# A change to a kernel

A Trainium2 kernel in raw Bass. Each change is traced through the code before it is run; then its result is given, and at the end why.

## The inputs

From the reference program:

~~~python
D_MODEL = 1024
BATCH = 1
SEQ = 1024
DEPTH = 1
DEC_BATCH = 1
DEC_SEQ = 64
PAST_LEN = 2048
CHUNK = 64
D_RNN = 1024
N_RNN_HEADS = 16
RNN_BLOCK = D_RNN // N_RNN_HEADS
CONV_W = 4
LRU_C = 8.0
N_HEADS = 16
HEAD_DIM = 64
D_ATTN = N_HEADS * HEAD_DIM
Q_BLOCK = 128
N_GROUPS = 4
EXPERTS_PER_GROUP = 8
N_EXPERTS = N_GROUPS * EXPERTS_PER_GROUP
TOP_K = 2
D_EXPERT = 512
MOE_BLOCK = 128
EPS = 1e-6
NEG_INF = -1e30
D_IN = 2 * D_RNN + 3 * D_ATTN + N_HEADS + 2 * D_MODEL
SPLIT_POINTS = (D_RNN, 2 * D_RNN, 2 * D_RNN + D_ATTN, 2 * D_RNN + 2 * D_ATTN, 2 * D_RNN + 3 * D_ATTN,
                2 * D_RNN + 3 * D_ATTN + N_HEADS, 2 * D_RNN + 3 * D_ATTN + N_HEADS + D_MODEL)
kernel_name = "hawk_fox_hier_moe_stream_step"
~~~

The reference program's inputs, by name, type and shape:

~~~text
x_prompt: float32 [1, 1024, 1024]
x_sample: float32 [1, 64, 1024]
cache_k: float32 [1, 1, 2048, 16, 64]
cache_v: float32 [1, 1, 2048, 16, 64]
cache_logf: float32 [1, 1, 2048, 16]
state_conv: float32 [1, 1, 3, 1024]
state_rglru: float32 [1, 1, 1024]
norm1_g: float32 [1, 1024]
w_in: float32 [1, 1024, 7184]
conv_w: float32 [1, 4, 1024]
conv_b: float32 [1, 1024]
w_a: float32 [1, 16, 64, 64]
b_a: float32 [1, 1024]
w_x: float32 [1, 16, 64, 64]
b_x: float32 [1, 1024]
lru_lambda: float32 [1, 1024]
b_f: float32 [1, 16]
q_norm_g: float32 [1, 64]
k_norm_g: float32 [1, 64]
w_rnn_out: float32 [1, 1024, 1024]
w_attn_out: float32 [1, 1024, 1024]
w_o: float32 [1, 1024, 1024]
norm2_g: float32 [1, 1024]
w_route_group: float32 [1, 1024, 4]
b_route_group: float32 [1, 4]
w_route_expert: float32 [1, 1024, 32]
b_route_expert: float32 [1, 32]
w_gate_e: float32 [1, 32, 1024, 512]
w_up_e: float32 [1, 32, 1024, 512]
w_down_e: float32 [1, 32, 512, 1024]
~~~

## The kernel

This version passes the check below. Parts that the changes do not touch are left out, as marked.

~~~python
import concourse.bass as bass
from concourse import mybir
from contextlib import ExitStack
F32 = mybir.dt.float32
F32R = mybir.dt.float32r
BF16 = mybir.dt.bfloat16
I32 = mybir.dt.int32
U32 = mybir.dt.uint32
ALU = mybir.AluOpType
ACT = mybir.ActivationFunctionType
X_AXIS = mybir.AxisListType.X
P = 128
D = 1024
KT = D // P
T_PROMPT, T_SAMPLE, PAST = 1024, 64, 2048
# ... lines 16 to 20 left out
BANK = 512
# ... lines 22 to 25 left out
HEADS, HD = 16, 64
# ... lines 27 to 29 left out
GROUPS, PER_GROUP = 4, 8
EXPERTS = GROUPS * PER_GROUP
F_EXP = 512
FT = F_EXP // P
TOP_K = 2
CAP = 96
OVER_MAX = TOP_K * T_ALL // CAP
BLOCKS_MAX = (EXPERTS + OVER_MAX + 1) // 2 * 2
SLOTS = BLOCKS_MAX * CAP
# ... lines 39 to 47 left out
class Chain:
    def __init__(self, eng, sem, base=0):
        self.eng, self.sem, self.base, self.n = eng, sem, base, 0
    def __call__(self, ins, tell=None):
# ... lines 52 to 54 left out
        if tell is not None:
# ... lines 56 to 58 left out
def alone(eng, g):
    eng.sem_inc(g.apart, 1)
# ... lines 61 to 67 left out
def log1p_steps(nc, chain, out, z, s, s2, acc):
    v = nc.vector
    chain(v.tensor_scalar(s, z, 2.0, None, ALU.add))
# ... lines 71 to 73 left out
    chain(v.tensor_scalar(acc, s2, 1.0 / 17.0, 1.0 / 15.0, ALU.mult, ALU.add))
    for k in (13, 11, 9, 7, 5, 3, 1):
        chain(v.tensor_tensor(acc, acc, s2, ALU.mult))
        chain(v.tensor_scalar(acc, acc, 1.0 / k, None, ALU.add))
    chain(v.scalar_tensor_tensor(out, acc, 2.0, s, ALU.mult, ALU.mult))
LOG1P_STEPS = 5 + 14 + 1
def normalize(nc, g):
    with ExitStack() as ctx:
        sb = lambda name, shape, dt=F32: ctx.enter_context(nc.sbuf_tensor(name, shape, dt))
# ... lines 83 to 100 left out
        with nc.Block() as block:
# ... lines 102 to 117 left out
            def _(act):
                def round_tile(t):
                    act.wait_ge(xT_taken, t + 1)
                    nc.scalar.copy(g.xh[:, :, t * P:(t + 1) * P], scaled[:, t % 2, :, :]).then_inc(xh_ready, 1)
# ... lines 122 to 136 left out
            def _(pool):
# ... lines 138 to 144 left out
                chain(nc.gpsimd.affine_select(out=g.before[:, :], in_=g.ones[:, :], compare_op=ALU.is_gt, fill=0.0,
# ... lines 146 to 166 left out
            def _(dve):
# ... lines 168 to 178 left out
                for t in range(NT):
                    dve.wait_ge(sq_ready, t + 1)
                    chain(nc.vector.tensor_scalar(rstd[:, t:t + 1], ss[:, t:t + 1], 1.0 / D, EPS, ALU.mult, ALU.add))
# ... lines 182 to 193 left out
def forget_gates(nc, g):
    with ExitStack() as ctx:
        sb = lambda name, shape, dt=F32: ctx.enter_context(nc.sbuf_tensor(name, shape, dt))
# ... lines 197 to 215 left out
        with nc.Block() as block:
# ... lines 217 to 264 left out
            def _(act):
                act.wait_ge(f_loaded, 48)
                nc.scalar.copy(wf_parts[0][:, :, :], w_f[:, :, :]).then_inc(wf_rounded, 1)
                act.wait_ge(fT_ready, 1)
                nc.scalar.copy(f_T[:, :], new_ps[:, 0:T_PAD]).then_inc(fT_taken, 1)
                for n in range(3):
                    act.wait_ge(g.w_loaded[n], 16)
                    nc.scalar.copy(g.w_parts[0][:, :, n * P:(n + 1) * P], g.w_raw[n % 2][:, :, :]).then_inc(g.w_rounded, 1)
                act.wait_ge(e_asked, 1)
                nc.scalar.activation(e[:, :], e[:, :], ACT.Exp).then_inc(e_ready, 1)
                nc.scalar.copy(c_parts[:, 2, :], ones_row[:, 0:T_PROMPT]).then_inc(c_split, 1)
                act.wait_ge(sums_ready, 1)
                nc.scalar.copy(c_parts[:, 0, :], neg_c_p[:, :]).then_inc(c_split, 1)
                nc.scalar.copy(cs_parts[:, 0, :], neg_c_s[:, :]).then_inc(c_split, 1)
            @block.vector
            def _(dve):
# ... lines 281 to 286 left out
                chain(v.tensor_tensor(z[:, 0:F].rearrange("p (t h) -> p t h", h=HEADS),
                                      f_ps[:, 0:F].rearrange("p (t h) -> p t h", h=HEADS),
                                      b_f[:, :].unsqueeze(1).to_broadcast([P, NT, HEADS]), ALU.add))
# ... lines 290 to 308 left out
def recurrent(nc, g):
    GATE_UNITS = 2 * len(CHUNKS)
    Y_CLEARS = 3
    Y_ROWS = (SLOTS - (EXPERTS - 1) * CAP) // (KT * Y_CLEARS)
    assert Y_ROWS <= P and Y_ROWS * Y_CLEARS * KT == SLOTS - (EXPERTS - 1) * CAP
    with ExitStack() as ctx:
        sb = lambda name, shape, dt=F32: ctx.enter_context(nc.sbuf_tensor(name, shape, dt))
# ... lines 316 to 321 left out
        H = CONV_W - 1
# ... lines 323 to 342 left out
        with nc.Block() as block:
# ... lines 344 to 380 left out
            def _(pool):
                nc.gpsimd.memset(zrows[:, :], 0.0).then_inc(zrows_ready, 1)
                pool.wait_ge(zrows_ready, 1)
                with pool.Fori(0, KT) as c:
                    pool.wait_ge(ux_ready, c + 1)
                    alone(pool, g)
                    for j in range(Y_CLEARS):
                        pool.dma_start(g.slot_y[bass.ds(c * (Y_CLEARS * Y_ROWS) + ((EXPERTS - 1) * CAP + j * Y_ROWS), Y_ROWS), :],
# ... lines 389 to 427 left out
            def _(act):
                def round_x(c):
                    act.wait_ge(x_loaded, c * 16 + 16)
                    nc.scalar.copy(wx_split[0][:, :, :], w_x[:, :, :]).then_inc(x_rounded, 1)
                def round_g(c):
                    act.wait_ge(g_loaded, c * 16 + 16)
                    nc.scalar.copy(wg_split[0][:, :, :], w_g[:, :, :]).then_inc(g_rounded, 1)
                def step(c, more):
# ... lines 436 to 438 left out
                    chain(nc.scalar.copy(conv_in[:, H:H + 2 * THIRD].rearrange("p (j t) -> p j t", t=THIRD), ux_ps[:, 0:2, 0:THIRD]))
                    chain(nc.scalar.copy(conv_in[:, H + 2 * THIRD:H + T_PROMPT], ux_ps[:, 2, 0:T_PROMPT - 2 * THIRD]))
                    chain(nc.scalar.copy(conv_in[:, 2 * H + T_PROMPT:], ux_ps[:, 2, T_PROMPT - 2 * THIRD:T_ALL - 2 * THIRD]))
                    for j in range(H):
                        at = H + T_PROMPT + j
                        chain(nc.scalar.copy(conv_in[:, at:at + 1], vec(V_HIST + j)), conv_ready if j == H - 1 else None)
                    if more:
                        round_x(c + 1)
                    else:
                        act.wait_ge(g.gate_loaded, KT * 16 + 16)
                        nc.scalar.copy(wx_split[0][:, :, :], w_x[:, :, :]).then_inc(g.gate_rounded, 1)
# ... lines 450 to 477 left out
            def _(dve):
# ... lines 479 to 489 left out
                def step(c, more):
# ... lines 491 to 494 left out
                    for dst, n, src in parts:
                        chain(v.tensor_scalar(u_sb[:, dst:dst + n], conv_in[:, src + H:src + H + n], vec(V_CONV + H),
                                              vec(V_CONVB), ALU.mult, ALU.add))
                    for j in range(H):
                        for dst, n, src in parts:
                            chain(v.scalar_tensor_tensor(u_sb[:, dst:dst + n], conv_in[:, src + j:src + j + n],
                                                         vec(V_CONV + j), u_sb[:, dst:dst + n], ALU.mult, ALU.add))
# ... lines 502 to 513 left out
                    chain(v.scalar_tensor_tensor(v_sb[:, :], v_sb[:, :], 1.0, th_sb[:, :], ALU.add, ALU.mult), var_ready)
# ... lines 515 to 518 left out
                    chain(v.tensor_tensor_scan(h_sb[:, 0:T_PROMPT], a_sb[:, 0:T_PROMPT], i_sb[:, 0:T_PROMPT], 0.0,
                                               ALU.mult, ALU.add))
                    chain(v.tensor_tensor_scan(h_sb[:, T_PROMPT:T_ALL], a_sb[:, T_PROMPT:T_ALL], i_sb[:, T_PROMPT:T_ALL],
                                               vec(V_H0), ALU.mult, ALU.add))
                    for n, at in enumerate((T_PROMPT - 1, T_ALL - 1)):
                        chain(v.tensor_copy(tails[:, 2 * H + n, bass.ds(c, 1)], h_sb[:, at:at + 1]))
# ... lines 525 to 537 left out
def project(nc, g, sems, call, branch, w_out, gate_col, add, tag):
    with ExitStack() as ctx:
        sb = lambda name, shape, dt=F32: ctx.enter_context(nc.sbuf_tensor(tag + name, shape, dt))
# ... lines 541 to 549 left out
        before = call * KT
# ... lines 551 to 556 left out
        with nc.Block() as block:
            @block.sync
            def _(sp):
# ... lines 560 to 565 left out
                for k in range(KT):
                    if k == 2 * (1 - call):
                        sp.wait_ge(g_split, before + 1)
                        load_p(0)
                    sp.dma_start(b_raw[:, k, :], branch[k]).then_inc(b_loaded[load_of(k)], 16)
                with sp.Fori(0, KT - 1) as c:
                    sp.wait_ge(p_split, before + c + 1)
                    alone(sp, g)
                    load_g(c + 1)
                    sp.wait_ge(g_split, before + c + 2)
# ... lines 576 to 581 left out
            def _(pe):
# ... lines 583 to 591 left out
                def gate(c):
                    pe.wait_ge(g_split, before + c + 1)
                    pe.wait_ge(sig_ready, before + c + 1)
                    one_product(gate_ps, wg_split, (g.xh, g.xl)).then_inc(gate_ready, 1)
                def proj(c):
                    pe.wait_ge(p_split, before + c + 1)
                    pe.wait_ge(proj_taken, before + c + 1)
                    for k in range(KT):
                        pe.wait_ge(b_split, before + k + 1)
# ... lines 601 to 611 left out
            def _(act):
                def round_g(c):
                    act.wait_ge(g_loaded, (before + c) * 16 + 16)
                    nc.scalar.copy(wg_split[0][:, :, :], w_raw[:, :, :]).then_inc(g_rounded, 1)
                def round_p(c):
                    act.wait_ge(p_loaded, (before + c) * 16 + 16)
                    nc.scalar.copy(wp_split[0][:, :, :], w_raw[:, :, :]).then_inc(p_rounded, 1)
                def step(c, more):
                    act.wait_ge(gate_ready, before + c + 1)
                    act.wait_ge(b_split, before + KT)
                    act.wait_ge(proj_taken, before + c + 1)
                    nc.scalar.activation(thirds(sig[:, :]), gate_ps[:, :, 0:THIRD], ACT.Sigmoid).then_inc(sig_ready, 1)
                    if more:
                        round_g(c + 1)
                        act.wait_ge(proj_ready, before + c + 1)
                        round_p(c + 1)
                    elif call == 0:
                        act.wait_ge(g.x_loaded, 16)
                        nc.scalar.copy(wg_split[0][:, :, :], w_raw[:, :, :]).then_inc(g.x_rounded, 1)
                if call == 0:
                    round_g(0)
                for k in range(KT):
# ... lines 634 to 636 left out
                    nc.scalar.copy(b_parts[0][:, k, :], b_raw[:, k, :]).then_inc(b_rounded, 1)
# ... lines 638 to 641 left out
            def _(dve):
                v = nc.vector
                def rest_g(c):
                    dve.wait_ge(g_rounded, before + c + 1)
                    v.tensor_tensor(wg_split[1][:, :, :], w_raw[:, :, :], wg_split[0][:, :, :], ALU.subtract).then_inc(g_split, 1)
                def rest_p(c):
                    dve.wait_ge(p_rounded, before + c + 1)
                    v.tensor_tensor(wp_split[1][:, :, :], w_raw[:, :, :], wp_split[0][:, :, :], ALU.subtract).then_inc(p_split, 1)
                V_STEPS = 2 if add else 1
                def step(c, more):
# ... lines 652 to 657 left out
                    dve.wait_ge(proj_ready, before + c + 1)
                    dve.wait_ge(sig_ready, before + c + 2)
                    m = g.mT[:, bass.ds(c, 1), 0:T_WIDE].rearrange("p o t -> p (o t)")
                    if add:
                        chain(v.tensor_tensor(thirds(sig[:, :]), thirds(sig[:, :]), proj_ps[:, :, 0:THIRD], ALU.mult))
                        chain(v.tensor_tensor(m, m, sig[:, :], ALU.add), proj_taken)
# ... lines 664 to 670 left out
                for k in range(KT):
                    if k == 2 * (1 - call):
                        rest_p(0)
                    dve.wait_ge(b_rounded, before + k + 1)
# ... lines 675 to 678 left out
def attend(nc, g):
# ... lines 680 to 724 left out
    with ExitStack() as ctx:
        sb = lambda name, shape, dt=F32: ctx.enter_context(nc.sbuf_tensor(name, shape, dt))
# ... lines 727 to 733 left out
        high = sb("qk_high", [P, 2, 2, T_PROMPT], F32R)
        cross = sb("qk_cross", [P, 2, 2, T_PROMPT], F32R)
        q_s, k_s = sb("q_s", [P, P]), sb("k_s", [P, T_SAMPLE])
        which, c_past, c_tail = sb("which", [4, P], F32R), sb("c_past", [4, PAST], F32R), sb("c_tail", [4, T_SAMPLE], F32R)
# ... lines 738 to 769 left out
        high_ready, cross_ready, copy_ready = ([sem(f"{n}_ready{h}") for h in range(2)] for n in ("high", "cross", "copy"))
# ... lines 771 to 778 left out
        with nc.Block() as block:
# ... lines 780 to 837 left out
            def _(pool):
                po = nc.gpsimd
                def load_c(p, h):
                    pool.dma_start(high[HD:HD + 3, h, 1, :], g.c_rows[bass.ds(p * 2 + h, 1)].rearrange("o r t -> (o r) t"))\
                        .then_inc(c_loaded[h], 16)
                def load_c_stream(p):
                    for r in range(2):
                        src = g.c_stream[r, bass.ds(p * 2, 2), :]
                        pool.dma_start(c_past[2 * r:2 * r + 2, :], src[:, 0:PAST]).then_inc(cs_loaded, 16)
                        pool.dma_start(c_tail[2 * r:2 * r + 2, :], src[:, PAST:]).then_inc(cs_loaded, 16)
# ... lines 848 to 860 left out
                def copy_high(p, h, c):
# ... lines 862 to 864 left out
                    po.tensor_copy(cross[0:HD, h, 0, cols], high[0:HD, h, 0, cols]).then_inc(copy_ready[h], 1)
# ... lines 866 to 872 left out
                pool.dma_start(g.which[:, :].rearrange("r c -> (r c)").unsqueeze(0), high[0:1, 1, 1, 0:BANK]).then_inc(which_stored, 16)
# ... lines 874 to 925 left out
            def _(pe):
# ... lines 927 to 945 left out
                def max_chunk(n):
# ... lines 947 to 950 left out
                    last = te.matmul(max_ps[:, 0:w], high[0:HD + 2, h, 0, t * P:(t + 1) * P], high[0:HD + 2, h, 1, c0:c0 + w],
# ... lines 952 to 977 left out
                def step(i, ahead):
# ... lines 979 to 984 left out
                    def score(s):
# ... lines 986 to 1000 left out
                        te.matmul(out[:, 0:q1 - q0], high[0:HD + 3, h, 1, j * P:(j + 1) * P], high[0:HD + 3, h, 0, q0:q1],
# ... lines 1002 to 1140 left out
            def _(act):
                sc = nc.scalar
                def take_tile(p, t, acc, first=False):
                    act.wait_ge(qkv_ready, p * NT + t + 1)
                    alone(act, g)
                    sc.copy(v_next[:, t, :], acc[:, 2 * P:QKV]).then_inc(tile_taken, 1)
                    sc.copy(qk_sb[:, t, :, :], acc[:, 0:2 * P].rearrange("p (n d) -> p n d", n=4)).then_inc(tile_taken, 1)
# ... lines 1148 to 1152 left out
                    sc.activation(squares[:, :, :], qk_sb[:, t, :, :], ACT.Square).then_inc(squared, 1)
                def round_w(p, n):
                    act.wait_ge(w_loaded[n], p * 16 + 16)
                    alone(act, g)
                    sc.copy(w_parts[0][:, :, n * P:(n + 1) * P], w_raw[n % 2][:, :, :]).then_inc(w_rounded, 1)
                def root(p, half):
# ... lines 1159 to 1161 left out
                    sc.activation(rstd[:, t0:t1, :], rstd[:, t0:t1, :], ACT.Sqrt).then_inc(rstd_ready, 1)
                def take_qk(h, b, bank):
                    cols = slice(2 * b * P, (2 * b + 2) * P)
                    by_z = turn_ps[0:HD, bank, :].rearrange("p (n z c) -> p z n c", n=2, z=2)
                    sc.copy(high[0:HD, h, :, cols].rearrange("p z (n c) -> p z n c", n=2), by_z).then_inc(chain_a, 1)
                    sc.copy(cross[HD:P, h, 1, cols].rearrange("p (n c) -> p n c", n=2), by_z[:, 1, :, :]).then_inc(high_ready[h], 1)
                def take_rows(u, bank):
                    h, c = UNITS[u]
                    sc.copy(high[HD:HD + 3, h, 0, c * BANK:(c + 1) * BANK], turn_ps[HD:HD + 3, bank, :]).then_inc(rows_ready, 1)
                act.wait_ge(chain_g, 10)
                sc.copy(high[0:1, 1, 1, 0:BANK], out_T[0:1, 0:BANK]).then_inc(ones_ready, 1)
                for h in range(2):
                    ones = sc.copy(high[HD:HD + 3, h, 0, :].rearrange("p (t c) -> p t c", c=P),
# ... lines 1175 to 1195 left out
                def step(i, ahead, more):
                    use = TURNS if ahead else TURNS_LAST
                    def exp(s):
# ... lines 1199 to 1204 left out
                        sc.activation(probsT[s % 2][:, 0:q1 - q0], st_ps[s % 2][:, 0:q1 - q0], ACT.Exp).then_inc(exp_ready, 1)
# ... lines 1206 to 1210 left out
                    def fill(item):
# ... lines 1212 to 1220 left out
                        elif what == "qs":
                            bank = await_turn(item)
                            for h in range(2):
                                sc.copy(q_s[rows_of(h), rows_of(h)], turn_ps[rows_of(h), bank, 0:HD]).then_inc(chain_a, 1)
                            sc.copy(k_s[:, :], turn_ps[:, bank, P:P + T_SAMPLE]).then_inc(qs_ready, 1)
# ... lines 1226 to 1228 left out
                        elif what == "past":
                            bank = await_turn(item)
                            sc.copy(kT_past[:, n * BANK:(n + 1) * BANK], turn_ps[:, bank, :]).then_inc(turn_taken[bank], 1)
                        elif what == "ss":
# ... lines 1233 to 1236 left out
                            sc.activation(probs_s[n][:, 0:w], turn_ps[:, bank, 0:w], ACT.Exp, bias=neg_max[:, n:n + 1],
# ... lines 1238 to 1241 left out
                        elif what == "root":
                            root(i + 1, n)
                            sc.activation(warm[:, n:n + 1], g.ident[:, 0:1], ACT.Exp).then_inc(chain_a, 1)
                        elif what == "w" and more:
                            round_w(i + 2, n)
                        elif what == "sp":
                            bank = await_turn(item)
                            rows, w = (P, BANK) if n < TAIL else (T_SAMPLE, P)
                            sc.copy(turned_s[n][0:rows, 0:w], turn_ps[0:rows, bank, 0:w]).then_inc(sp_ready, 1)
# ... lines 1251 to 1253 left out
                            if n == TAIL:
                                act.wait_ge(scale_asked, i + 1)
                                alone(act, g)
                                sc.activation(scale[:, :], neg_max[:, 0:NP], ACT.Exp, bias=neg_max[:, NP:NP + 1], scale=-1.0)\
                                    .then_inc(scale_ready, 1)
                    x = 0
                    sc.activation(warm[:, 2:3], g.ident[:, 0:1], ACT.Exp).then_inc(chain_a, 1)
# ... lines 1261 to 1287 left out
            def _(dve):
# ... lines 1289 to 1306 left out
                def mean(chain, p, half):
# ... lines 1308 to 1310 left out
                    chain(v.tensor_scalar(rstd[:, t0:t1, :], rstd[:, t0:t1, :], 1.0 / HD, EPS, ALU.mult, ALU.add))
# ... lines 1312 to 1319 left out
                def take_cross(p, h, b, bank):
# ... lines 1321 to 1325 left out
                    for z in range(2):
                        into = slice(HD, P) if z == 0 else slice(0, HD)
                        v.tensor_tensor(halves(cross[into, h, z, cols]), by_z[:, z, :, :], halves(high[0:HD, h, z, cols]),
                                        ALU.subtract).then_inc(cross_ready[h], 1)
                def maximum(i, n):
                    u, t, c0 = MAXES[n]
                    w = min(BANK, (t + 1) * P - c0)
                    taken = n if i is None else max_count(i, n)
# ... lines 1334 to 1360 left out
                def step(i, ahead):
                    use = TURNS if ahead else TURNS_LAST
                    chain = Chain(dve, chain_v, i * V_STEPS + V_FIRST)
                    def take_out(n):
# ... lines 1365 to 1374 left out
                        into = out_T[mine, c * BANK + n0:c * BANK + n1]
                        chain(v.reciprocal(into, out_ps[u % 2][other, n0:n1]))
                        chain(v.tensor_tensor(into, out_ps[u % 2][mine, n0:n1], into, ALU.mult), out_taken if q == OUTS - 1 else None)
# ... lines 1378 to 1382 left out
                    def fill(item):
# ... lines 1384 to 1413 left out
                        elif what == "sum":
# ... lines 1415 to 1421 left out
                            for c in range(1, NP):
                                chain(v.scalar_tensor_tensor(o_s, o_part[:, c, :], scale[:, c:c + 1], o_s, ALU.mult, ALU.add),
# ... lines 1424 to 1447 left out
class RouteTables:
    def __init__(self, nc, ctx):
        OVER = BLOCKS_MAX - EXPERTS
        sb = lambda name, shape, dt=F32: ctx.enter_context(nc.sbuf_tensor("t_" + name, shape, dt))
        self.bias = sb("bias", [P, GROUPS + EXPERTS])
        self.counting, self.numbers = sb("counting_i", [P, CAP], I32), sb("numbers_i", [P, NT], I32)
# ... lines 1454 to 1456 left out
        self.ones_e = sb("ones_e", [P, EXPERTS])
def merge(nc, g, x1, xn2, logits, tables):
    R = GROUPS + EXPERTS
    with ExitStack() as ctx:
        sb = lambda name, shape, dt=F32: ctx.enter_context(nc.sbuf_tensor("m_" + name, shape, dt))
# ... lines 1462 to 1468 left out
        turned_sb = [raw[:, 0, :].rearrange("p (k t) -> p k t", k=KT) for raw in w_raw]
# ... lines 1470 to 1485 left out
        with nc.Block() as block:
            @block.sync
            def _(sp):
# ... lines 1489 to 1496 left out
                sp.dma_start(tables.bias[:, GROUPS:], row(g.b_route_expert[0]).to_broadcast([P, EXPERTS])).then_inc(r_loaded, 16)
# ... lines 1498 to 1556 left out
            def _(act):
                sc = nc.scalar
                chain = Chain(act, chain_a)
                def take(t):
# ... lines 1561 to 1563 left out
                    chain(sc.copy(turned_sb[t % 2][:, :, :], turn_ps[:, :, :]), turn_taken)
                def round_m(t):
                    if t >= 2:
                        act.wait_ge(prod_ready, t - 1)
                    sc.copy(m_parts[t % 2][0][:, :, 0:rows(t)], g.mT[:, :, t * P:t * P + rows(t)]).then_inc(m_rounded, 1)
                round_m(0)
                for n in range(W_PARTS):
                    act.wait_ge(w_loaded[n % 2], 16 * (n // 2 + 1))
                    sc.copy(w_o[0][:, ks_of(n), :], w_raw[n % 2][:, :, :]).then_inc(w_rounded, 1)
                round_m(1)
                for t in range(NT):
# ... lines 1575 to 1579 left out
                    chain(sc.activation(xn2[:, t, :], x1[:, t, :], ACT.Square, accum_out=ss[:, t:t + 1]), sq_ready)
                    act.wait_ge(mean_ready, t + 1)
                    chain(sc.activation(ss[:, t:t + 1], ss[:, t:t + 1], ACT.Sqrt), rstd_ready)
                    take(t)
            @block.vector
            def _(dve):
# ... lines 1586 to 1600 left out
                chain(v.tensor_scalar(tables.down4[:, :], tables.ramp[:, 0:GROUPS], -1.0, float(GROUPS), ALU.mult, ALU.add))
                chain(v.tensor_scalar(tables.down8[:, :], tables.ramp[:, 0:PER_GROUP], -1.0, float(PER_GROUP), ALU.mult, ALU.add))
                chain(v.tensor_scalar(tables.steps[:, :], tables.ramp[:, 1:BLOCKS_MAX - EXPERTS + 1], float(CAP), None, ALU.mult))
                for t in range(NT):
                    dve.wait_ge(prod_ready, t + 1)
                    n = rows(t)
                    chain(v.tensor_tensor(x1[0:n, t, :], x1[0:n, t, :], prod[0:n, t % 2, :], ALU.add), x1_ready)
# ... lines 1608 to 1610 left out
                    chain(v.tensor_scalar(ss[:, t:t + 1], ss[:, t:t + 1], 1.0 / D, EPS, ALU.mult, ALU.add))
# ... lines 1612 to 1617 left out
                chain(v.tensor_tensor(logits[:, :, :], logits[:, :, :], tables.bias[:, :].unsqueeze(1).to_broadcast([P, NT, R]), ALU.add))
def route(nc, g, w, s, tables, logits, gates, slots, passes, expert_of, tokens):
    OVER = BLOCKS_MAX - EXPERTS
    WIDE = tokens.shape[1]
    with ExitStack() as ctx:
        sb = lambda name, shape, dt=F32: ctx.enter_context(nc.sbuf_tensor("q_" + name, shape, dt))
        ramp, number, steps, ones_e = tables.ramp, tables.number, tables.steps, tables.ones_e
        down4, down8 = tables.down4, tables.down8
        resume, after_or_at = sb("resume", [P, EXPERTS, NT]), sb("after_or_at", [P, P])
# ... lines 1627 to 1634 left out
        both, run = sb("both", [P, EXPERTS, NT]), sb("run", [P, EXPERTS, NT])
        weighed = sb("weighed", [P, NT, EXPERTS])
        over, over_end, over_start = sb("over", [P, EXPERTS]), sb("over_end", [P, EXPERTS]), sb("over_start", [P, EXPERTS])
        compared = sb("compared", [P, EXPERTS, OVER])
        rank, expert, start, times, block_of, slot_f = (sb(n, [P, TOP_K, NT]) for n in
                                                        ("rank", "expert", "start", "times", "block_of", "slot_f"))
        ge = sb("ge", [P, TOP_K * NT, OVER])
        pass_cmp, pass_sum = sb("pass_cmp", [1, OVER // 2]), sb("pass_sum", [1, 1])
        table_f = sb("table_f", [1, BLOCKS_MAX])
# ... lines 1644 to 1649 left out
        W = NT * EXPERTS
        with nc.Block() as block:
            @block.sync
            def _(sp):
                for c in range(PIECES):
                    w.load(sp, g, c, 0)
# ... lines 1656 to 1664 left out
            def _(act):
# ... lines 1666 to 1669 left out
                for c in range(RING):
                    act.wait_ge(w.loaded[c], 16)
                    nc.scalar.copy(s.w_hi[c][:, :], w.raw[c][:, :]).then_inc(s.wh_ready, 1)
            @block.tensor
            def _(pe):
# ... lines 1675 to 1678 left out
                nc.tensor.matmul(counts_ps[:, 1, 0:EXPERTS], g.ones[:, :], run[:, :, NT - 1], start=True, stop=True).then_inc(counts_ready, 1)
# ... lines 1680 to 1685 left out
            def _(dve):
                v, chain = nc.vector, Chain(dve, chain_v)
                tt, ts = v.tensor_tensor, v.tensor_scalar
                wide = lambda ap: ap.unsqueeze(1).to_broadcast([P, NT, EXPERTS])
# ... lines 1690 to 1694 left out
                chain(tt(after_or_at[:, :], g.before[:, :], g.ones[:, :], ALU.subtract))
# ... lines 1696 to 1704 left out
                chain(v.scalar_tensor_tensor(wide8[:, :, :], pick[0][:, :, :], NEG, inner[:, :, :], ALU.mult, ALU.add))
# ... lines 1706 to 1712 left out
                chain(tt(both[:, :, :].rearrange("p e t -> p t e"), flat[0], flat[1], ALU.add))
# ... lines 1714 to 1716 left out
                chain(v.tensor_tensor_scan(whole(run[:, :, :]), whole(resume[:, :, :]), whole(both[:, :, :]), 0.0,
                                           ALU.mult, ALU.add), both_ready)
                chain(tt(s3[:, :], s3[:, :], s1[:, :], ALU.subtract), exp_asked)
                for n in range(TOP_K):
                    chain(tt(weighed[:, :, :], flat[n], wide(ramp[:, 0:EXPERTS]), ALU.mult))
                    chain(v.reduce_sum(expert[:, n, :], weighed[:, :, :], axis=X_AXIS))
                dve.wait_ge(counts_ready, 1)
                ranks = counts_ps[:, 0, 0:W].rearrange("p (e t) -> p t e", t=NT)
                chain(tt(compared[:, :, :], counts_ps[:, 1, 0:EXPERTS].unsqueeze(2).to_broadcast([P, EXPERTS, OVER]),
                         steps[:, :].unsqueeze(1).to_broadcast([P, EXPERTS, OVER]), ALU.is_gt))
                chain(v.reduce_sum(over[:, :], compared[:, :, :], axis=X_AXIS))
                chain(v.tensor_tensor_scan(over_end[:, :], ones_e[:, :], over[:, :], 0.0, ALU.mult, ALU.add))
# ... lines 1729 to 1737 left out
                chain(v.scalar_tensor_tensor(two(rank), two(times), -float(CAP), two(rank), ALU.mult, ALU.add))
                chain(tt(two(block_of), two(start), two(times), ALU.add))
                chain(tt(two(block_of), two(block_of), two(expert), ALU.subtract))
                chain(ts(two(block_of), two(block_of), float(EXPERTS - 1), None, ALU.add))
                chain(ts(two(slot_f), two(times), 1.0, None, ALU.min))
                chain(tt(two(block_of), two(block_of), two(slot_f), ALU.mult))
                chain(tt(two(block_of), two(block_of), two(expert), ALU.add))
                both_of = number_of[:, :, :, :].rearrange("p s t b -> p (s t) b")
                chain(tt(row_of[:, :, :], two(rank).unsqueeze(2).to_broadcast([P, TOP_K * NT, CAP]),
                         ramp[:, :].unsqueeze(1).to_broadcast([P, TOP_K * NT, CAP]), ALU.is_equal))
                chain(tt(both_of, two(block_of).unsqueeze(2).to_broadcast([P, TOP_K * NT, WIDE]),
                         ramp[:, 0:WIDE].unsqueeze(1).to_broadcast([P, TOP_K * NT, WIDE]), ALU.is_equal))
                for n in range(TOP_K):
                    chain(tt(number_of[:, n, :, :], number_of[:, n, :, :].bitcast(F32),
                             number[:, :].unsqueeze(2).to_broadcast([P, NT, WIDE]), ALU.mult),
                          rows_ready if n == TOP_K - 1 else None)
                chain(v.scalar_tensor_tensor(two(slot_f), two(block_of), float(CAP), two(rank), ALU.mult, ALU.add))
                chain(v.tensor_copy(slots[:, :, :], slot_f[:, :, :]))
                dve.wait_ge(exp_ready, 2)
                chain(v.reduce_sum(s4[:, :], wide4[:, :, :], axis=X_AXIS))
                chain(v.reciprocal(s4[:, :], s4[:, :]))
                chain(ts(s1[:, :], s3[:, :], 1.0, None, ALU.add))
                chain(v.reciprocal(s1[:, :], s1[:, :]))
                dve.wait_ge(tokens_ready, 1)
                chain(v.tensor_copy(s.token[:, :], tokens_ps[:, 0:1]), first_ready)
                chain(v.tensor_copy(tokens[:, :], tokens_ps[:, :]))
                chain(ts(pass_cmp[:, :], ramp[0:1, 0:OVER // 2], 2.0, None, ALU.mult))
                chain(tt(pass_cmp[:, :], over_end[0:1, EXPERTS - 1:EXPERTS].to_broadcast([1, OVER // 2]), pass_cmp[:, :], ALU.is_gt))
                chain(v.reduce_sum(pass_sum[:, :], pass_cmp[:, :], axis=X_AXIS))
                chain(ts(passes[:, :], pass_sum[:, :], float(EXPERTS // 2), None, ALU.add))
                chain(v.tensor_copy(table_f[:, 0:EXPERTS], ramp[0:1, 0:EXPERTS]))
                by_block = compared[0:1, :, :].rearrange("p e o -> p (e o)").rearrange("p (o e) -> p o e", e=EXPERTS)
                chain(tt(by_block, over_end[0:1, :].unsqueeze(1).to_broadcast([1, OVER, EXPERTS]),
                         ramp[0:1, 0:OVER].unsqueeze(2).to_broadcast([1, OVER, EXPERTS]), ALU.is_le))
                chain(v.reduce_sum(table_f[:, EXPERTS:], by_block, axis=X_AXIS))
                chain(ts(table_f[:, :], table_f[:, :], float(EXPERTS - 1), None, ALU.min))
                chain(v.tensor_copy(expert_of[:, :], table_f[:, :]))
                chain(tt(gates[:, 0, :], s1[:, :], s4[:, :], ALU.mult))
                chain(tt(gates[:, 1, :], gates[:, 0, :], s3[:, :], ALU.mult))
                for c in range(RING):
                    dve.wait_ge(s.wh_ready, c + 1)
                    tt(s.w_lo[c][:, :], w.raw[c][:, :], s.w_hi[c][:, :], ALU.subtract).then_inc(s.wl_ready, 1)
PIECES, PIECE, RING = 6, 2048, 3
class ExpertWeights:
# ... lines 1782 to 1795 stand in the diff
        self.xb, self.token = sb("x", [CAP, D]), sb("token", [CAP, 1], U32)
        self.w_hi, self.w_lo = ([sb(f"w_{part}{u}", [P, PIECE], F32R) for u in range(RING)] for part in ("hi", "lo"))
        self.x_loaded, self.wh_ready, self.wl_ready = g.sem("e_x_loaded"), g.sem("e_wh_ready"), g.sem("e_wl_ready")
def experts(nc, g, w, s, passes, expert_of, tokens, x1, gates, slots):
    with ExitStack() as ctx:
        sb = lambda name, shape, dt=F32: ctx.enter_context(nc.sbuf_tensor("e_" + name, shape, dt))
        xb, token, w_hi, w_lo = s.xb, s.token, s.w_hi, s.w_lo
        x_hi, x_lo = sb("xT_hi", [P, KT, CAP], F32R), sb("xT_lo", [P, KT, CAP], F32R)
        act_sb, h_sb = sb("act", [CAP, F_EXP]), sb("h", [CAP, F_EXP])
        h_hi, h_lo = sb("hT_hi", [P, FT, CAP], F32R), sb("hT_lo", [P, FT, CAP], F32R)
        y_sb = sb("y", [CAP, D])
        got = [sb(f"got{t}", [P, D]) for t in range(NT)]
        late, early, g_1 = (sb(name, [P, NT]) for name in ("late", "early", "g_1"))
        s_f, g_f = sb("s_f", [P, TOP_K, NT]), sb("g_f", [P, TOP_K, NT])
        order = sb("order", [P, TOP_K, NT], U32)
        rows = lambda t: T_SAMPLE if t == PT else P
        xT_ps = ctx.enter_context(nc.psum_tensor("e_xT_ps", [P, 2, BANK], F32))
        hT_ps = ctx.enter_context(nc.psum_tensor("e_hT_ps", [P, BANK], F32))
        gate_ps = ctx.enter_context(nc.psum_tensor("e_gate_ps", [CAP, F_EXP], F32))
        up_ps = ctx.enter_context(nc.psum_tensor("e_up_ps", [CAP, F_EXP], F32))
        y_ps = ctx.enter_context(nc.psum_tensor("e_y_ps", [CAP, D], F32))
        sem = lambda name: g.sem("e_" + name)
        x_turned, xh_ready, xl_ready = sem("x_turned"), sem("xh_ready"), sem("xl_ready")
        x_loaded, wh_ready, wl_ready, w_used = s.x_loaded, s.wh_ready, s.wl_ready, sem("w_used")
        act_ready, h_ready, h_turned = sem("act_ready"), sem("h_ready"), sem("h_turned")
        hh_ready, hl_ready, y_kept, y_stored = sem("hh_ready"), sem("hl_ready"), sem("y_kept"), sem("y_stored")
        gathered = [sem(f"gathered{t}") for t in range(NT)]
        ordered, chain_s, summed, out_stored = sem("ordered"), sem("chain_s"), sem("summed"), sem("out_stored")
        limits = dict(min_val=EXPERTS // 2, max_val=BLOCKS_MAX // 2)
        x_view = lambda t: t[:, :, :].rearrange("p (a k) c -> p a (k c)", a=2)
        h_view = lambda t: t[:, :, :].rearrange("p f c -> p (f c)")
        with nc.Block() as block:
            @block.sync
            def _(sp):
                def load_in(e, split):
                    for c in range(4):
                        sp.wait_ge(wh_ready, split + c + 1)
                        sp.wait_ge(wl_ready, split + c + 1)
                        alone(sp, g)
                        w.load(sp, g, c, e)
                def load_down(e, ready):
                    for c in range(4, PIECES):
                        sp.wait_ge(wh_ready, ready[c - 4])
                        sp.wait_ge(wl_ready, ready[c - 4])
                        alone(sp, g)
                        w.load(sp, g, c, e)
                expert = lambda at: sp.value_load(expert_of[0:1, bass.ds(at, 1)], min_val=0, max_val=EXPERTS - 1)
                n = sp.value_load(passes[0:1, 0:1], **limits)
                load_in(expert(1), 0)
# ... lines 1845 to 1851 stand in the diff
                    sp.dma_start(out, x1[0:rows(t), t, :]).then_inc(out_stored, 16)
                sp.wait_ge(out_stored, 16 * NT)
            @block.gpsimd
            def _(pool):
                def gather_x(b, taken):
                    nc.gpsimd.tensor_copy(token[:, :], tokens[:, bass.ds(b, 1)]).then_inc(g.taken, 1)
                    pool.wait_ge(g.taken, taken)
                    alone(pool, g)
                    pool.indirect_dma_start(out=xb[:, :], out_offset=None, in_=g.normed[:, :],
                                            in_offset=bass.IndirectOffsetOnAxis(ap=token[:, 0:1], axis=0)).then_inc(x_loaded, 16)
                n = pool.value_load(passes[0:1, 0:1], **limits)
                with pool.Fori(0, n * 2) as i:
                    pool.wait_ge(x_turned, i + 1)
                    alone(pool, g)
                    gather_x(i + 1, i + (g.taken_was + 1))
                pool.wait_ge(x_loaded, n * 32 + 16)
                alone(pool, g)
                def collect(pick, t):
                    pool.indirect_dma_start(out=got[t][0:rows(t), :], out_offset=None, in_=g.slot_y[:, :],
                                            in_offset=bass.IndirectOffsetOnAxis(ap=order[0:rows(t), pick, t:t + 1], axis=0))\
                        .then_inc(gathered[t], 16)
                pool.wait_ge(ordered, 1)
# ... lines 1874 to 1883 left out
            def _(pe):
# ... lines 1885 to 1898 left out
                def piece(c, u, at):
                    pe.wait_ge(wh_ready, at + 1)
                    pe.wait_ge(wl_ready, at + 1)
                    alone(pe, g)
                    for r in range(4):
# ... lines 1904 to 1910 left out
                        last = product(nc, out, parts, (w_hi[u][:, cols], w_lo[u][:, cols]), k == 0, k == last_k)
                    last.then_inc(w_used, 1)
                def inner(b, later):
# ... lines 1914 to 1919 left out
                    piece(0, 0, b * PIECES)
                    if later:
                        turn_h(b - 1)
                    piece(1, 1, b * PIECES + 1)
                    piece(2, 2, b * PIECES + 2)
                    piece(3, 0, b * PIECES + 3)
                def outer(b, u, at):
                    pe.wait_ge(hh_ready, b + 1)
                    pe.wait_ge(hl_ready, b + 1)
                    alone(pe, g)
                    pe.wait_ge(y_kept, b + 1)
                    alone(pe, g)
                    piece(4, u, at)
                    piece(5, u + 1, at + 1)
                n = pe.value_load(passes[0:1, 0:1], **limits)
                pe.sem_inc(y_kept, 1)
                pe.sem_inc(w_used, RING)
                turn_x(0)
                inner(0, False)
                turn_x(1)
                pe.wait_ge(w_used, RING + 4)
                pe.sem_inc(w_used, 2)
                with pe.Fori(0, n * 2 - 1) as i:
                    inner(i + 1, True)
                    turn_x(i + 2)
                    outer(i, 1, i * PIECES + PIECES + 4)
                turn_h(n * 2 - 1)
                outer(n * 2 - 1, 0, n * (2 * PIECES))
# ... lines 1948 to 1958 stand in the diff
                def high_h(b):
                    act.wait_ge(h_turned, b + 1)
                    sc.copy(h_view(h_hi), hT_ps[:, 0:FT * CAP]).then_inc(hh_ready, 1)
                def silu(b):
                    act.wait_ge(w_used, b * PIECES + RING + 2)
                    sc.activation(act_sb[:, :], gate_ps[:, :], ACT.Silu).then_inc(act_ready, 1)
                def keep_y(b, used):
                    act.wait_ge(w_used, used + RING)
                    act.wait_ge(y_stored, b * 16 + 32)
                    alone(act, g)
                    sc.copy(y_sb[:, :], y_ps[:, :]).then_inc(y_kept, 1)
                def store_y(b):
                    act.wait_ge(y_kept, b + 2)
                    alone(act, g)
                    act.dma_start(g.slot_y[bass.ds(b * CAP, CAP), :], y_sb[:, :]).then_inc(y_stored, 16)
                def step(b, later):
                    at = b * PIECES
                    high(0, 0, b, at)
                    high(1, 1, b, at + 1)
                    high(2, 2, b, at + 2)
                    if later:
                        keep_y(b - 2, at)
                    high_h(b - 1)
                    high(3, 0, b, at + 3)
                    silu(b)
                    if later:
                        store_y(b - 2)
                    high(4, 1, b - 1, at + 4)
                    high(5, 2, b - 1, at + 5)
                    high_x(b + 1)
                n = act.value_load(passes[0:1, 0:1], **limits)
                act.sem_inc(y_stored, 32)
                high_x(0)
                high(3, 0, 0, 3)
                silu(0)
                high_x(1)
                act.wait_ge(wh_ready, 4)
                act.sem_inc(wh_ready, 2)
# ... lines 1997 to 2006 stand in the diff
                act.wait_ge(y_stored, n * 32 + 32)
                alone(act, g)
            @block.vector
            def _(dve):
                v = nc.vector
                def low(c, u, at):
                    dve.wait_ge(wh_ready, at + 1)
                    dve.wait_ge(w_used, at + 1)
                    alone(dve, g)
                    v.tensor_tensor(w_lo[u][:, :], w.raw[c][:, :], w_hi[u][:, :], ALU.subtract).then_inc(wl_ready, 1)
                def low_x(b):
                    dve.wait_ge(xh_ready, b + 1)
                    v.tensor_tensor(x_view(x_lo), xT_ps[:, :, 0:4 * CAP], x_view(x_hi), ALU.subtract).then_inc(xl_ready, 1)
                def low_h(b):
                    dve.wait_ge(hh_ready, b + 1)
                    v.tensor_tensor(h_view(h_lo), hT_ps[:, 0:FT * CAP], h_view(h_hi), ALU.subtract).then_inc(hl_ready, 1)
                def hidden(b):
                    dve.wait_ge(act_ready, b + 1)
                    dve.wait_ge(w_used, b * PIECES + RING + 4)
                    alone(dve, g)
                    v.tensor_tensor(h_sb[:, :], act_sb[:, :], up_ps[:, :], ALU.mult).then_inc(h_ready, 1)
                n = dve.value_load(passes[0:1, 0:1], **limits)
                chain = Chain(dve, chain_s)
                low_x(0)
                low(3, 0, 3)
                hidden(0)
                low_x(1)
                dve.wait_ge(wl_ready, 4)
                dve.sem_inc(wl_ready, 2)
                with dve.Fori(0, n * 2 - 1) as i:
                    at = i * PIECES + PIECES
                    low(0, 0, at)
                    low(1, 1, at + 1)
                    low(2, 2, at + 2)
                    low_h(i)
                    low(3, 0, at + 3)
                    low(4, 1, at + 4)
# ... lines 2044 to 2051 stand in the diff
                for pick, swapped, kept in ((0, late, early), (1, early, late)):
                    chain(v.tensor_tensor(order[:, pick, :], s_f[:, 0, :], s_f[:, 1, :], ALU.max if pick else ALU.min),
                          ordered if pick else None)
                    chain(v.tensor_tensor(g_f[:, pick, :], gates[:, 0, :], kept[:, :], ALU.mult))
                    chain(v.tensor_tensor(g_1[:, :], gates[:, 1, :], swapped[:, :], ALU.mult))
                    chain(v.tensor_tensor(g_f[:, pick, :], g_f[:, pick, :], g_1[:, :], ALU.add))
                low_h(n * 2 - 1)
                for pick in range(TOP_K):
                    for t in range(NT):
                        dve.wait_ge(gathered[t], 16 * pick + 16)
                        if pick:
                            dve.wait_ge(summed, t + 1)
                        v.scalar_tensor_tensor(x1[0:rows(t), t, :], got[t][0:rows(t), :], g_f[0:rows(t), pick, t:t + 1],
                                               x1[0:rows(t), t, :], ALU.mult, ALU.add).then_inc(summed, 1)
def back(nc, g, mixed):
    with ExitStack() as ctx:
        sb = lambda name, shape, dt=F32: ctx.enter_context(nc.sbuf_tensor(name, shape, dt))
        x1 = sb("x1", [P, NT, D])
        gates, slots = sb("gates", [P, TOP_K, NT]), sb("slots", [P, TOP_K, NT], U32)
        passes, expert_of = sb("passes", [1, 1], I32), sb("expert_of", [1, BLOCKS_MAX], I32)
        tokens = sb("tokens", [CAP, BLOCKS_MAX + 2], U32)
        with nc.sbuf_tensor("logits", [P, NT, GROUPS + EXPERTS], F32) as logits, ExitStack() as kept:
            tables = RouteTables(nc, kept)
            with nc.sbuf_tensor("xn2", [P, NT, D], F32) as xn2:
                merge(nc, g, x1, xn2, logits, tables)
            mixed.close()
            with ExitStack() as weights:
                w = ExpertWeights(nc, g, weights)
                s = ExpertParts(nc, g, weights)
                route(nc, g, w, s, tables, logits, gates, slots, passes, expert_of, tokens)
                experts(nc, g, w, s, passes, expert_of, tokens, x1, gates, slots)
_INS = ["x_prompt", "x_sample", "cache_k", "cache_v", "cache_logf", "state_conv", "state_rglru", "norm1_g", "w_in",
        "conv_w", "conv_b", "w_a", "b_a", "w_x", "b_x", "lru_lambda", "b_f", "q_norm_g", "k_norm_g", "w_rnn_out",
        "w_attn_out", "w_o", "norm2_g", "w_route_group", "b_route_group", "w_route_expert", "b_route_expert",
        "w_gate_e", "w_up_e", "w_down_e"]
_OUTS = [("out_y_p", (1, T_PROMPT, D)), ("out_y_s", (1, T_SAMPLE, D)),
         ("out_k_p", (1, 1, T_PROMPT, HEADS, HD)), ("out_v_p", (1, 1, T_PROMPT, HEADS, HD)),
         ("out_lf_p", (1, 1, T_PROMPT, HEADS)), ("out_conv_p", (1, 1, CONV_W - 1, D)), ("out_h_p", (1, 1, D)),
         ("out_k_s", (1, 1, T_SAMPLE, HEADS, HD)), ("out_v_s", (1, 1, T_SAMPLE, HEADS, HD)),
         ("out_lf_s", (1, 1, T_SAMPLE, HEADS)), ("out_conv_s", (1, 1, CONV_W - 1, D)), ("out_h_s", (1, 1, D))]
class Shared:
    pass
def layer(nc, ctx, a):
    g = Shared()
    (g.x_prompt, g.x_sample, g.cache_k, g.cache_v, g.cache_logf, g.state_conv, g.state_rglru, g.norm1_g, g.w_in,
     g.conv_w, g.conv_b, g.w_a, g.b_a, g.w_x, g.b_x, g.lru_lambda, g.b_f, g.q_norm_g, g.k_norm_g, g.w_rnn_out,
# ... lines 2098 to 2101 left out
    sb = lambda name, shape, dt=F32: ctx.enter_context(nc.sbuf_tensor(name, shape, dt))
# ... lines 2103 to 2119 left out
    g.c_stream = nc.dram_tensor("c_stream", [2, HEADS, KV_SAMPLE], F32R, kind="Internal").ap()
    g.which = nc.dram_tensor("which_rows", [4, P], F32R, kind="Internal").ap()
    g.ident, g.ones, g.before = sb("ident", [P, P]), sb("ones", [P, P]), sb("before", [P, P])
# ... lines 2123 to 2155 left out
    with g.right:
        back(nc, g, mixed)
# ... lines 2158 to 2172 left out
~~~

## The check

Each version is built for the chip and then run in the instruction-level simulator with its race detector on. The run must end, and the outputs must be finite and agree with the reference within bounds. A version can fail by a data race, a semaphore race, a deadlock, NaN or inf, wrong values, a read of memory that it has not written, or a refusal by the build. The simulator fills memory that was never written with NaN and refuses most reads of bytes that still belong to an earlier tile.

## Change 1, to the kernel above

~~~diff
--- before.py
+++ after.py
@@ -1782,14 +1782,14 @@
     def __init__(self, nc, g, ctx):
         self.raw = [ctx.enter_context(nc.sbuf_tensor(f"e_raw{c}", [P, PIECE], F32)) for c in range(PIECES)]
         self.loaded = [g.sem(f"e_loaded{c}") for c in range(PIECES)]
-    def load(self, sp, g, c, e):
+    def load(self, sp, g, c, e, into=None):
         half = slice(c % 2 * 2, c % 2 * 2 + 2)
         if c < 4:
             w = (g.w_gate_e, g.w_up_e)[c // 2]
             src = w[0, bass.ds(e, 1)].rearrange("o (a p b) n -> p (o a) (b n)", p=P, b=2)[:, half, :]
         else:
             src = g.w_down_e[0, bass.ds(e, 1)].rearrange("o (a p) n -> p (o a) n", p=P)[:, half, :]
-        sp.dma_start(self.raw[c][:, :].rearrange("p (a n) -> p a n", a=2), src).then_inc(self.loaded[c], 16)
+        sp.dma_start(self.raw[c if into is None else into][:, :].rearrange("p (a n) -> p a n", a=2), src).then_inc(self.loaded[c], 16)
 class ExpertParts:
     def __init__(self, nc, g, ctx):
         sb = lambda name, shape, dt=F32: ctx.enter_context(nc.sbuf_tensor("e_" + name, shape, dt))
@@ -1845,7 +1845,12 @@
                 with sp.Fori(0, n * 2 - 2) as i:
                     load_in(expert(i + 2), i * PIECES + PIECES)
                     load_down(expert(i + 1), (i * PIECES + PIECES + 5, i * PIECES + PIECES + 6))
-                load_down(expert(n * 2 - 1), (n * (2 * PIECES), n * (2 * PIECES)))
+                last = expert(n * 2 - 1)
+                for u in range(2):
+                    sp.wait_ge(wh_ready, n * (2 * PIECES) - (PIECES - 1 - u))
+                    sp.wait_ge(wl_ready, n * (2 * PIECES) - (PIECES - 1 - u))
+                    alone(sp, g)
+                    w.load(sp, g, 4 + u, last, u)
                 for t in range(NT):
                     sp.wait_ge(summed, NT + t + 1)
                     out = g.out_y_s[0] if t == PT else g.out_y_p[0, t * P:(t + 1) * P, :]
@@ -1948,11 +1953,11 @@
             @block.scalar
             def _(act):
                 sc = nc.scalar
-                def high(c, u, b, at):
+                def high(c, u, b, at, raw=None):
                     act.wait_ge(w.loaded[c], b * 16 + 16)
                     act.wait_ge(w_used, at + 1)
                     alone(act, g)
-                    sc.copy(w_hi[u][:, :], w.raw[c][:, :]).then_inc(wh_ready, 1)
+                    sc.copy(w_hi[u][:, :], w.raw[c if raw is None else raw][:, :]).then_inc(wh_ready, 1)
                 def high_x(b):
                     act.wait_ge(x_turned, b + 1)
                     sc.copy(x_view(x_hi), xT_ps[:, :, 0:4 * CAP]).then_inc(xh_ready, 1)
@@ -1997,10 +2002,10 @@
                 step(1, False)
                 with act.Fori(0, n * 2 - 2) as i:
                     step(i + 2, True)
-                high(4, 0, n * 2 - 1, n * (2 * PIECES))
-                high(5, 1, n * 2 - 1, n * (2 * PIECES) + 1)
+                high(4, 0, n * 2 - 1, n * (2 * PIECES), raw=0)
+                high(5, 1, n * 2 - 1, n * (2 * PIECES) + 1, raw=1)
+                high_h(n * 2 - 1)
                 keep_y(n * 2 - 2, n * (2 * PIECES))
-                high_h(n * 2 - 1)
                 store_y(n * 2 - 2)
                 keep_y(n * 2 - 1, n * (2 * PIECES) + 2)
                 store_y(n * 2 - 1)
@@ -2044,8 +2049,8 @@
                     low(5, 2, at + 5)
                     hidden(i + 1)
                     low_x(i + 2)
-                low(4, 0, n * (2 * PIECES))
-                low(5, 1, n * (2 * PIECES) + 1)
+                low(0, 0, n * (2 * PIECES))
+                low(1, 1, n * (2 * PIECES) + 1)
                 chain(v.tensor_copy(s_f[:, :, :], slots[:, :, :]))
                 chain(v.tensor_tensor(late[:, :], s_f[:, 0, :], s_f[:, 1, :], ALU.is_gt))
                 chain(v.tensor_scalar(early[:, :], late[:, :], -1.0, 1.0, ALU.mult, ALU.add))
~~~

### Trace

1. The diff, hunk by hunk.
 - `load` gains `into`: the destination may be another raw buffer, while the semaphore stays `self.loaded[c]`.
 - SP tail: `load_down(expert(n * 2 - 1), ...)`, which waited for 12n on both counters, becomes two loads of pieces 4 and 5 into `raw[0]` and `raw[1]`. Their waits are 12n-5 and 12n-4 on `wh_ready` and `wl_ready`.
 - ACT `high` gains `raw`, defaulting to c.
 - ACT tail: `high(4,...)` and `high(5,...)` read raw 0 and 1, and `high_h` moves before `keep_y`.
 - DVE tail: `low(4,0,...)`, `low(5,1,...)` become `low(0,0,...)`, `low(1,1,...)`.

2. Numbering of split pieces. The prologue yields 4 splits, and `act.sem_inc(wh_ready, 2)` brings `wh_ready` to 6; DVE does the same for `wl_ready`. Block b's pieces 0 to 3 have indices 6b to 6b+3. Pieces 4 and 5 of block b-1 have 6b+4 and 6b+5. Index k raises both counters to k+1. The last block is 2n-1, so its piece 0 is index 12n-6 (count 12n-5) and its piece 1 is 12n-5 (count 12n-4). Its own down pieces are 12n and 12n+1. With n = 16: 186, 187, then 192, 193.

3. Are `raw[0]` and `raw[1]` free when they are overwritten? For u = 0 the wait value is n*12-5 = 187, met when both `high(0)` and `low(0)` of block 31 have completed. For u = 1 it is 188, piece 1 of that block. Both readers have finished, and no later block uses these buffers. The overwrite is safe under both waits.

4. Shapes and source. `into` changes only the tile; each raw tile is [P, PIECE] and is viewed with a=2. The source is still `w_down_e` for `last`, half 0 for c=4 and half 1 for c=5. The operand is legal, and the bytes are what `high(4)` wants.

5. Do the new readers see the new bytes? `high(4, 0, n*2-1, 12n, raw=0)` waits `w.loaded[4] >= (2n-1)*16+16`, which is 512 for n = 16. That total requires every load of piece 4, the new one included. `raw[0]` is then complete. DVE's `low(0, 0, 192)` waits `wh_ready >= 193`, raised by that copy, and reads `raw[0]` and `w_hi[0]`. `low(1,1,193)` waits for 194. `w.loaded[0]` is not consulted on DVE. These final reads are ordered.

6. Ring slots. `w_used` starts at 3, gets 4 from `inner(0)`, then 2, then 6 per PE trip. Index 192 waits 193, so the pieces up to index 189 are consumed, covering slot 0's last user 189. Index 193 waits 194, covering slot 1's user 190. Both are reached in `outer(30)`, so they close.

7. Does the moved `high_h` deadlock? It waits `h_turned >= 32`, from PE's `turn_h(31)`, after the loop. The loop's last `outer(30)` needs `y_kept >= 31`: 1 from the initial increment plus `keep_y(0)` to `keep_y(29)`, the last of them inside `step(31, True)`. PE reaches `turn_h(31)` without `keep_y(30)` by the printed lines. Its body is left out, but it sits before `outer(31)`, where the `y_kept >= 32` wait is printed. `keep_y(30, 192)` then waits `w_used >= 195`, the total at PE loop end. No cycle appears.

8. Which semaphore count does the earlier load carry? Were two loads on `loaded[4]` kept apart before, and are they still? In the last SP loop trip i = 2n-3 = 29, `load_down(expert(30), (185, 186))` issues block 30's piece 4 after `wh_ready >= 185` and piece 5 after 186. Count 185 is `high(4, 1, 29, 184)`, which had waited `loaded[4] >= 480`, so the previous load had landed. In the loop each load therefore waits for the consumer of the previous one. The removed tail waited 192, which only follows `high(4)` and `high(5)` for block 30 (indices 190 and 191, counts 191 and 192). That kept one load per semaphore in flight.

9. The new tail waits only 187 for piece 4. Count 187 comes from `high(0, 0, 31, 186)`. That instruction waits `w.loaded[0] >= 512` and `w_used >= 187`. Does either imply that block 30's piece 4 has landed? `loaded[0]` counts other DMAs. `w_used >= 187` means the pieces at indices up to 183 are consumed, all of them from earlier loads. The same holds for `low(0)`. In `step(31)` the first wait on block 30's down load is `high(4, 1, 30, 190)`, after `high(0)` to `high(3)`. Nothing orders the completion of block 30's piece 4 before SP issues block 31's piece 4.

10. Consequence. Both DMAs increment `loaded[4]`: block 30's takes it from 480 towards 496, block 31's adds another 16. `high(4, 1, 30, 190)` waits for 496 and reads `raw[4]`. The Trainium skill's DMA page says that a DMA's engines finish independently, that completion is not FIFO per issuing engine, and that two in-flight DMAs sharing one semaphore can satisfy the first one's threshold by the second one's increments. Both being on SP's queue does not close this. A part of block 31's increments can meet the wait while part of `raw[4]` is still unwritten.

11. Does `alone(sp, g)` close it? Its printed line is `eng.sem_inc(g.apart, 1)`, an increment, not a wait on a load. Piece 5 repeats the fault: the new load waits 188, while `high(5, 2, 30, 191)` waits `loaded[5] >= 496` and has not been required.

12. Weighing. Buffer reuse, final split reads, ring slots and the ACT reorder hold. The missing order is on `loaded[4]` and `loaded[5]`, structural on every schedule since no happens-before path exists from block 30's completion to block 31's issue. The stale read of `raw[4]` is only a consequence of a mixed count, so the ambiguous wait would be met first. The forecast is a semaphore race on `loaded[4]`.

Verdict before the run: it fails with a semaphore race (chance of passing: 8 in 100).

### Result

The version failed with a semaphore race.

~~~text
SemaphoreRace: Activation (I-8899) waits for semaphore $131 e_loaded4 >= 496, which can be met by SP (I-8292) (incremented it to 496) and also by SP (I-8337) (incremented it to 512): on hardware the wait may pass after either.
~~~

## Trying a fix

Steps 9 to 11 found it. Activation's wait for `e_loaded4` >= 496 belongs to block 30; SP I-8292 completes that count, while I-8337, the redirected load, reaches 512 unordered. SP must first wait for the earlier load; piece 5 needs the same on `loaded[5]`.

~~~diff
--- before.py
+++ after.py
@@ -1851,4 +1851,6 @@
                     sp.wait_ge(wl_ready, n * (2 * PIECES) - (PIECES - 1 - u))
                     alone(sp, g)
+                    sp.wait_ge(w.loaded[4 + u], n * 32 - 16)
+                    alone(sp, g)
                     w.load(sp, g, 4 + u, last, u)
                 for t in range(NT):
~~~

Blocks 0 to 2n-2 give 2n-1 loads per semaphore, hence 32n-16, or 496 for n = 16. Each tail load now follows all increments that Activation's earlier wait counts. SP has already issued those loads, so the new wait cannot deadlock. The early reuse of `raw[0]` and `raw[1]` stays. The moved `high_h` is the remaining risk, but `turn_h` follows `outer(30)` on PE, so `h_hi` should be free. Chance of passing: 88 in 100.

The patched version ran through, but was refused by a rule of the check.

~~~text
negative_wait: it waits on a semaphore against a negative constant, or a register that may be negative, for which a chip waits for ever: leave such a wait out: ['SP_tmp_8328', 'SP_tmp_8335', 'SP_tmp_8344']
~~~

### A second try, on top of the first

No semaphore race is reported now, but the check's rule on waits refuses the form of the patch. The SP tail holds three distinct subtracting expressions: 12n-5, 12n-4 and the added 32n-16. They likely are the three named registers. All are positive for n >= 16, yet the rule does not accept that; other printed waits fold to non-negative constants. A repair needs the same order without subtraction. With the initial 3, `w_used` reaches k+4 after index k, so 12n means index 12n-4, piece 2 of the last block, is consumed. Pieces 0 and 1 were therefore split. Counting the tail loads on `loaded[0]` and `loaded[1]`, whose previous loads are by then consumed, frees `loaded[4]` and `loaded[5]` of mixed counts.

~~~diff
--- before.py
+++ after.py
@@ -1790,5 +1790,6 @@
         else:
             src = g.w_down_e[0, bass.ds(e, 1)].rearrange("o (a p) n -> p (o a) n", p=P)[:, half, :]
-        sp.dma_start(self.raw[c if into is None else into][:, :].rearrange("p (a n) -> p a n", a=2), src).then_inc(self.loaded[c], 16)
+        at = c if into is None else into
+        sp.dma_start(self.raw[at][:, :].rearrange("p (a n) -> p a n", a=2), src).then_inc(self.loaded[at], 16)
 class ExpertParts:
     def __init__(self, nc, g, ctx):
@@ -1848,8 +1849,5 @@
                 last = expert(n * 2 - 1)
                 for u in range(2):
-                    sp.wait_ge(wh_ready, n * (2 * PIECES) - (PIECES - 1 - u))
-                    sp.wait_ge(wl_ready, n * (2 * PIECES) - (PIECES - 1 - u))
-                    alone(sp, g)
-                    sp.wait_ge(w.loaded[4 + u], n * 32 - 16)
+                    sp.wait_ge(w_used, n * (2 * PIECES))
                     alone(sp, g)
                     w.load(sp, g, 4 + u, last, u)
@@ -2005,6 +2003,6 @@
                 with act.Fori(0, n * 2 - 2) as i:
                     step(i + 2, True)
-                high(4, 0, n * 2 - 1, n * (2 * PIECES), raw=0)
-                high(5, 1, n * 2 - 1, n * (2 * PIECES) + 1, raw=1)
+                high(0, 0, n * 2, n * (2 * PIECES))
+                high(1, 1, n * 2, n * (2 * PIECES) + 1)
                 high_h(n * 2 - 1)
                 keep_y(n * 2 - 2, n * (2 * PIECES))
~~~

Each of `loaded[0]` and `loaded[1]` gets 2n block loads, 32n, and the tail load makes 32n+16, exactly what `high` with b = 2n awaits. PE reaches `w_used` 12n in `inner(2n-1)`, without any tail load, so no cycle arises. The loads still precede the old wait's condition and reuse the same buffers. No subtracting SP wait remains. The residual risk is the moved `high_h` and the left-out PE lines. Chance of passing: 88 in 100.

The patched version passed the check.

The pass confirms the separate counts together with `w_used` at 12n and the moved `high_h`; no hunk was run alone, nor was the version run on a chip. The first try's "SP must first wait" is too strong, since counting on `loaded[0]` and `loaded[1]` also separates the loads. The second try's "A repair needs the same order without subtraction" is too strong as well: the tail loads no longer follow the landing of block 30's down loads, and `keep_y(n * 2 - 2, ...)` still subtracts before its count folds to 32n. The fault is cured, but with more order than needed: both loads wait until piece 2 of the last block is multiplied, where change 1 waited only for the splits of pieces 0 and 1. The old tail wait already implied this count, through the `w_used` wait of `high(5)` at index 12n-1, so the wait for the landing and splitting of block 30's down pieces is dropped, with that for the split of piece 3 of the last block. `high` keeps an unused `raw`.

## Why change 1 failed

The deciding rule is the Trainium skill's DMA page: engines finish independently, so two in-flight DMAs sharing a semaphore can fill one threshold early. The old tail wait, behind both down splits of the previous block, protected these lines. A chip could read a partly stale `raw[4]` (not run).

A second rule refuses a wait on a possibly negative register, since a chip waits for ever on a negative count; positive values here did not exempt it.

The trace in hindsight. The forecast was right: steps 8 to 10 decided it.

Step 6 is false in "Both are reached in `outer(30)`". `w_used` reaches 193 at index 189, which is piece 3 of `inner(31)`; only 194, index 190, is from `outer(30)`. The slots stay ordered.

Steps 2 and 3 give the tail waits their right values, but the trace does not ask whether a wait that subtracts from n is accepted. The race hid that question until the first try ran.

Step 7 rests on the unprinted body of `turn_h`, and step 11 on an `alone` followed by left-out lines. The first message settles that `alone` does not order this pair; the patched version keeps the moved `high_h` and does not hang. Step 11's piece 5 fault on `loaded[5]` is absent there, since that load counts on `loaded[1]`.

To carry over. When a DMA is redirected to another buffer and issued earlier, check which semaphore it increments, and, where a wait counts the previous DMA on that semaphore but not the new one, whether the new issue is ordered after that wait or after all the increments that it counts; freedom of the destination buffer does not show that. Write a wait's count so that no subtraction from a register is left once it is folded: `b + 2` with b = `n * 2 - 2` passed here.
